# A change to a kernel

A Trainium2 kernel in Tile. Each change is traced through the code before it is run; then its result is given, and at the end why.

## The inputs

From the reference program:

~~~python
D_MODEL = 1024
BATCH = 1
SEQ = 256
DEPTH = 2
CTX_LEN = 256
GRID_W = 64
ATTN_HEADS = 8
ATTN_KV_HEADS = 2
HEAD_DIM = 64
WINDOW = 128
WBLOCK = 128
ROPE_THETA = 10000.0
HG_HEADS = 4
HG_DK = 128
HG_DV = 128
HG_CHUNK = 64
N_EXPERTS = 16
EXPERT_FF = 1024
CAPACITY_FACTOR = 2
N_MOD = 6
LN_EPS = 1e-6
DEEPNORM_ALPHA = (2 * DEPTH) ** 0.25
DEEPNORM_BETA = (8 * DEPTH) ** -0.25
ATTN_Q_DIM = ATTN_HEADS * HEAD_DIM
ATTN_KV_DIM = ATTN_KV_HEADS * HEAD_DIM
HG_K_DIM = HG_HEADS * HG_DK
HG_V_DIM = HG_HEADS * HG_DV
IN_SIZES = (ATTN_Q_DIM, ATTN_KV_DIM, ATTN_KV_DIM, HG_K_DIM, HG_K_DIM, HG_K_DIM, HG_V_DIM, HG_V_DIM, D_MODEL, D_MODEL)
IN_DIM = sum(IN_SIZES)
kernel_name = 'hybrid_swa_hgrn2_ecmoe_diffusion_block'
_drawn_inputs = setup_inputs
def setup_inputs(seed: int = 0) -> dict:
    key = jax.random.key(seed)
    ks = jax.random.split(key, 24)
    f32 = jnp.float32
    def nrm(k, shape, scale):
        return jax.random.normal(k, shape, f32) * scale
    D = D_MODEL
    return {
        'x': nrm(ks[0], (BATCH, SEQ, D), 1.0),
        'c': nrm(ks[1], (BATCH, D), 1.0),
        'ctx': nrm(ks[2], (BATCH, CTX_LEN, D), 1.0),
        'c_ctx': nrm(ks[3], (D,), 1.0),
        'w_mod': nrm(ks[4], (DEPTH, D, N_MOD * D), D ** -0.5),
        'b_mod': nrm(ks[5], (DEPTH, N_MOD * D), 0.02),
        'w_in': nrm(ks[6], (DEPTH, D, IN_DIM), D ** -0.5),
        'attn_sink': nrm(ks[7], (DEPTH, ATTN_HEADS), 1.0),
        'hgrn_lb_fw': nrm(ks[8], (DEPTH, HG_K_DIM), 0.5),
        'hgrn_lb_bw': nrm(ks[9], (DEPTH, HG_K_DIM), 0.5),
        'hgrn_norm_g': 1.0 + nrm(ks[10], (DEPTH, HG_V_DIM), 0.02),
        'w_branch_attn': nrm(ks[11], (DEPTH, ATTN_Q_DIM, D), DEEPNORM_BETA * ATTN_Q_DIM ** -0.5),
        'w_branch_hgrn': nrm(ks[12], (DEPTH, HG_V_DIM, D), DEEPNORM_BETA * HG_V_DIM ** -0.5),
        'w_out': nrm(ks[13], (DEPTH, D, D), DEEPNORM_BETA * D ** -0.5),
        'w_router': nrm(ks[14], (DEPTH, D, N_EXPERTS), D ** -0.5),
        'w_gate': nrm(ks[15], (DEPTH, N_EXPERTS, D, EXPERT_FF), D ** -0.5),
        'w_up': nrm(ks[16], (DEPTH, N_EXPERTS, D, EXPERT_FF), D ** -0.5),
        'w_down': nrm(ks[17], (DEPTH, N_EXPERTS, EXPERT_FF, D), DEEPNORM_BETA * EXPERT_FF ** -0.5),
        'ln_g': 1.0 + nrm(ks[18], (DEPTH, 2, D), 0.02),
        'ln_b': nrm(ks[19], (DEPTH, 2, D), 0.02),
    }
def setup_inputs(seed=0):
    import zlib
    import numpy as np
    out = dict(_drawn_inputs(seed))
    spreads = {}
    factors = {'ctx': 10.899,
     'b_mod': 4.84,
     'attn_sink': 48.417,
     'hgrn_lb_fw': 22.03,
     'hgrn_lb_bw': 8.0,
     'hgrn_norm_g': 34.956}
    for name, (base, spread) in spreads.items():
        noise = np.random.default_rng([zlib.crc32(name.encode()), seed]).standard_normal(out[name].shape)
        drawn = base * np.exp(spread * noise) if base else spread * noise
        out[name] = jnp.asarray(drawn.astype(out[name].dtype))
    for name, factor in factors.items():
        out[name] = (out[name] * factor).astype(out[name].dtype)
    return out
~~~

## The kernel

This version passes the check below. Parts that the changes do not touch are left out, as marked.

~~~python
import itertools
import math
from contextlib import ExitStack
import numpy as np
import concourse.bass as bass
import concourse.tile as tile
from concourse import mybir
from concourse._compat import with_exitstack
F32 = mybir.dt.float32
F32R = mybir.dt.float32r
I32 = mybir.dt.int32
AF = mybir.ActivationFunctionType
ALU = mybir.AluOpType
AX = mybir.AxisListType
PSUM = bass.MemoryType.PSUM
D = 1024
KT = D // 128
DEPTH = 2
HEADS = 8
DH = 64
NE = 16
CAP = 32
FF = 1024
HH = 4
IN_DIM = 5376
EPS = 1e-6
ALPHA = (2 * DEPTH) ** 0.25
O_QA, O_KA, O_VA, O_QH, O_ZF, O_ZB, O_IH, O_GH, O_GA, O_GB = (
    0, 512, 640, 768, 1280, 1792, 2304, 2816, 3328, 4352)
C_ID, C_ROT, C_COS, C_SIN, C_WM, C_TRI, C_ONE, C_IOTA, C_SEL, C_SUM, C_END = (
    0, 128, 256, 512, 768, 1024, 1152, 1280, 1312, 1408, 1424)
NEG = -1.0e30
PRI = 100
CH = 150
SPOTS = 24
LATE = (8, 8)
WMP = 12
AHEAD = (2, 7)
EARLY = ((7,),(7,))
# ... lines 40 to 75 left out
def _dram(t, offset, pattern):
    return bass.AP(tensor=t.tensor, offset=t.offset + offset, ap=pattern)
def _view(t, offset, pattern):
    return bass.AP(tensor=t.tensor, offset=t.offset + offset, ap=[list(t.ap[0])] + pattern)
class HL:
    def __init__(self, hi, lo):
        self.hi, self.lo = hi, lo
    def __getitem__(self, k):
        return HL(self.hi[k], self.lo[k])
@with_exitstack
def tile_kernel(ctx, tc, x, c, ctx_in, c_ctx, w_mod, b_mod, w_in, attn_sink, lb_fw, lb_bw, norm_g,
                w_br_a, w_br_h, w_out, w_router, w_gate, w_up, w_down, ln_g, ln_b, cst_d, msk_d, out):
    nc = tc.nc
    mm = nc.tensor.matmul
    def pool(stack, name, bufs=1, **kw):
        return stack.enter_context(tc.tile_pool(name=name, bufs=bufs, reuse_waits="tile", **kw))
    P = pool(ctx, "P")
    T = pool(ctx, "T")
    PS = ctx.enter_context(tc.tile_pool(name="PS", bufs=1, space=PSUM))
    def ps(tag, bufs):
        return PS.tile([128, 512], F32, name=tag, tag=tag, bufs=bufs)
    def acc():
        return ps("acc", 2)
    def tr():
        return ps("tr", 1)
    def hsb():
        return ps("hs", 1)
    def ob():
        return ps("o", 1)
    def mdb():
        return ps("md", 1)
    turn = [0]
    def tr3():
        turn[0] += 1
        return (tr, hsb, mdb)[turn[0] % 3]()
    def scb():
        return ps("sc", 2)
    def t2(name, tag="t2", bufs=2):
        return T.tile([128, 512], F32, name=name, tag=tag, bufs=bufs)
    def te(name):
        return t2(name, "te", 2)
    def tp(name):
        return t2(name, "tp", 1)
    def in_order(chain, ins):
        if chain:
            tc.add_manual_dep(ins.ins, chain[0].ins.name,
                              mybir.DependencyInfo(mybir.DependencyClass.NoSync, mybir.DependencyReason.DATA),
                              reason="order")
        chain[:] = [ins]
    def mm3(p, a, b, start, stop, **kw):
        mm(p, a.hi, b.hi, start=start, stop=False, **kw)
        mm(p, a.hi, b.lo, start=False, stop=False, **kw)
        mm(p, a.lo, b.hi, start=False, stop=stop, **kw)
# ... lines 129 to 132 left out
    cst = P.tile([128, C_END], F32, name="cst")
    in_order(first, nc.sync.dma_start(cst[:, :128], cst_d[:, :128]))
    ident = cst[:, C_ID:C_ID + 128]
    nhalf = P.tile([128, 8], F32, name="nhalf")
    nc.gpsimd.memset(nhalf, -0.5)
    neg = P.tile([128, 1], F32, name="neg")
    nc.gpsimd.memset(neg, -1.0)
    pt = tr()
    nc.tensor.transpose(pt[:, :16], crow, ident[:16, :16])
    ccol = P.tile([128, 16], F32, name="ccol")
    nc.vector.tensor_copy(ccol, pt[:, :16])
    scol = P.tile([128, KT, 32], F32, name="scol")
    nc.gpsimd.memset(scol, 0.0)
    sg = P.tile([128, 16], F32, name="sg")
# ... lines 147 to 149 left out
    msk = P.tile([128, 6, 32], I32, name="msk")
    nc.gpsimd.dma_start(msk.rearrange("p b c -> p (b c)"), msk_d)
    sink = P.tile([128, DEPTH, HEADS], F32, name="sink")
# ... lines 153 to 156 left out
    pt = ob()
    nc.tensor.transpose(pt[:, :24], rows, ident[:24, :24])
    cols = P.tile([128, 24], F32, name="cols")
    nc.vector.tensor_copy(cols, pt[:, :24])
    ng = cols[:, 16:24]
    lbc = P.tile([128, 2, HH], F32, name="lbc")
    olb = P.tile([128, 2, HH], F32, name="olb")
    lt = P.tile([128, 4, 2, HH], F32, name="lt")
# ... lines 165 to 176 left out
    MT = {l: P.tile([128, 12, 4, 2], F32, name=f"modT{l}") for l in range(DEPTH)}
    BM = P.tile([128, DEPTH, 12, 4], F32, name="bmod")
    brow = t2("brow")[:96, :128]
    nc.gpsimd.dma_start(brow, _dram(b_mod, 0, [[128, 96], [1, 128]]))
    pt = ob()
    nc.tensor.transpose(pt[:, :96], brow, ident[:96, :96])
    nc.vector.tensor_copy(BM.rearrange("p l q m -> p (l q m)"), pt[:, :96])
    for sec in (1, 4):
        v = BM[:, :, 2 * sec:2 * sec + 2]
        nc.vector.tensor_scalar(v, v, 1.0, None, op0=ALU.add)
    def mod_cols(l, pm, a, q0, dq, ns):
        nc.vector.tensor_copy(a, pm[:, 0:256])
        pt = mdb()
        for m in range(2):
            nc.tensor.transpose(pt[:, 128 * m:128 * m + 128], a[:, 128 * m:128 * m + 128], ident)
        pv = pt[:, 0:256].rearrange("p (m q j r) -> p q j m r", m=2, q=2, j=2)
        for s in range(ns):
            for q in range(2):
                nc.vector.tensor_tensor(MT[l][:, q0 + dq * q, :, s].rearrange("p (j m) -> p j m", j=2), pv[:, q, :, :, s],
                                        BM[:, l, q0 + dq * q].rearrange("p (j m) -> p j m", j=2), op=ALU.add)
    def mod_first(M0, g):
        pm = mdb()
        for k in range(KT):
            w = M0.tile([128, 1024], F32, name="wmod", bufs=8)
            in_order(first, nc.sync.dma_start(w.rearrange("p (a n) -> p a n", a=2),
                                              _dram(w_mod, k * 128 * 6 * D + 512 * g, [[6 * D, 128], [D, 2], [1, 512]])))
            for j in range(4):
                mm(pm[32 * j:32 * j + 32, 0:256], scol[:, k, :], w[:, 256 * j:256 * j + 256],
                   start=(k == 0), stop=(k == KT - 1))
        mod_cols(0, pm, t2("row")[:, 0:256], g, 2, 2)
    def mod_steps(l, q0, ns):
        state = {}
        def load(k, md):
            w = md.tile([128, 1024], F32, name="wmod", tag="wmod", bufs=2)
            ins = nc.sync.dma_start(w, _dram(w_mod, l * D * 6 * D + k * 128 * 6 * D + 512 * q0, [[6 * D, 128], [1, 1024]]))
            if first:
                in_order(first[:], ins)
            state[k] = w
        def work(k, md):
            if k == 0:
                state["p"] = mdb()
            pm, w = state["p"], state.pop(k)
            for j in range(4):
                mm(pm[32 * j:32 * j + 32, 0:256], scol[:, k, :], w[:, 256 * j:256 * j + 256],
                   start=(k == 0), stop=(k == KT - 1))
            if k < KT - 1:
                return
            mod_cols(l, pm, md.tile([128, 256], F32, name="mrow", tag="mrow", bufs=1), q0, 1, ns)
        return [(lambda md, k=k: load(k, md), lambda md, k=k: work(k, md)) for k in range(KT)]
    def mcol(l, sec, k, s):
        return MT[l][:, 2 * sec + k // 4, k % 4, s:s + 1]
    def bcast_rows(l, sec, dst, S, after=()):
        for s in range(S):
            for h in range(2):
                p = tr3()
                for m in range(4):
                    ins = nc.tensor.transpose(p[:, 128 * m:128 * m + 128],
                                              MT[l][:, 2 * sec + h, m, s:s + 1].to_broadcast([128, 128]), ident)
                    if after:
                        in_order(list(after), ins)
                nc.scalar.copy(dst[:, s, 512 * h:512 * h + 512], p)
    pows = []
    def ln_stats(src, n):
        st = T.tile([128, 2, 6], F32, name="st", tag="st" + n, bufs=2)
        mv = T.tile([128, 3], F32, name="mv", tag="mv" + n, bufs=3)
        for h in range(2):
            nc.vector.bn_stats(st[:, h], src[:, 512 * h:512 * h + 512])
        nc.vector.bn_aggr(mv[:, 0:2], st)
        nc.vector.tensor_scalar(mv[:, 2:3], mv[:, 1:2], EPS, None, op0=ALU.add)
        pows.append(nc.gpsimd.tensor_tensor(mv[:, 2:3], mv[:, 2:3], nhalf[:, 0:1], op=ALU.pow))
        return mv[:, 0:1], mv[:, 2:3]
    def ln_plain(dst, src, act=False):
        mu, r = ln_stats(src, "p")
        if act:
            m = T.tile([128, 1], F32, name="mr", tag="mr", bufs=2)
            nc.gpsimd.tensor_tensor(m, mu, r, op=ALU.mult)
            pows.append(nc.gpsimd.tensor_tensor(m, m, neg, op=ALU.mult))
            nc.scalar.activation(dst, src, AF.Identity, bias=m, scale=r)
        else:
            nc.vector.tensor_scalar(dst, src, mu, r, op0=ALU.subtract, op1=ALU.mult)
    def ln_params(l, i, dst, after=None):
        for d, src in zip(dst, (ln_g, ln_b)):
            if after:
                in_order(after, nc.sync.dma_start(d, _dram(src, (2 * l + i) * D, [[0, 128], [1, D]])))
            else:
                nc.gpsimd.dma_start(d, _dram(src, (2 * l + i) * D, [[0, 128], [1, D]]))
    def ln_affine(dst, src, lnp, share=False):
        mu, r = ln_stats(src, "a")
        nc.vector.scalar_tensor_tensor(dst, src, mu, lnp[0], op0=ALU.subtract, op1=ALU.mult)
        if share:
            nc.scalar.mul(dst, dst, r)
            nc.gpsimd.tensor_add(dst, dst, lnp[1])
        else:
            nc.vector.scalar_tensor_tensor(dst, dst, r, lnp[1], op0=ALU.mult, op1=ALU.add)
    def transposed(xh, s, k, sink_fn, p):
        for j in range(2):
            for i in range(2):
                nc.tensor.transpose(p[:, 256 * j + 128 * i:256 * j + 128 * i + 128],
                                    xh(2 * s + i)[:, 128 * (k + j):128 * (k + j) + 128], ident)
        for j in range(2):
            sink_fn(k + j, p[:, 256 * j:256 * j + 256], j)
    def modulate(eng, o, i, l, sec_sh, sec_sc, k, s):
        if eng:
            nc.vector.tensor_scalar(o, i, mcol(l, sec_sc, k, s), mcol(l, sec_sh, k, s), op0=ALU.mult, op1=ALU.add)
        else:
            nc.scalar.activation(o, i, AF.Identity, bias=mcol(l, sec_sh, k, s), scale=mcol(l, sec_sc, k, s))
    def to_uT(l, uT, xh, streams, banks=None, ks=range(0, KT, 2)):
        for k in ks:
            for s in streams:
                u = te("u")
                def sink_fn(kk, p, j):
                    modulate(j, u[:, 256 * j:256 * j + 256], p, l, 0, 1, kk, s)
                transposed(xh, s, k, sink_fn, banks[(k // 2 + 2 * s) % 4]() if banks else (tr, hsb, scb, scb, ob, acc)[(k + s) % 6]())
                d = uT[:, k:k + 2, 256 * s:256 * s + 256]
                uv = u.rearrange("p (a b) -> p a b", a=2)
                nc.scalar.copy(d.hi, uv)
                sub = nc.vector.tensor_sub(d.lo, uv, d.hi)
        return sub
    XX = []
    ready = []
    sX, sZ = ExitStack(), ExitStack()
    def new_X():
        for i, v in enumerate((x, ctx_in)):
            XP = pool(sX if i else ctx, f"X{i}", side="right")
            xt = XP.tile([128, 2, D], F32, name=f"X{i}")
            nc.gpsimd.dma_start(xt, _dram(v, 0, [[D, 128], [128 * D, 2], [1, D]]))
            XX.extend(xt[:, j, :] for j in range(2))
        return XX
    def xh_first(s0):
        L = pool(s0, "L0")
        xh0 = L.tile([128, 4, D], F32, name="xh0")
        for t in range(4):
            xi = L.tile([128, D], F32, name="xi", bufs=4)
            nc.scalar.dma_start(xi, (x if t < 2 else ctx_in)[0, 128 * (t % 2):128 * (t % 2) + 128, :])
            ln_plain(xh0[:, t, :], xi)
        return lambda t: xh0[:, t, :]
    def front(l, fillers, X=None, finish=None):
        last = l == DEPTH - 1
        S = 1 if last else 2
        NT = 2 * S
        TQ = 128 * NT
        wbase = l * D * IN_DIM
        st = ExitStack()
        HLp = pool(st, f"HL{l}")
        RW = pool(st, f"RW{l}")
        WM = pool(st, f"WM{l}")
        sU, sC = ExitStack(), ExitStack()
        def raw(name):
            return RW.tile([128, 2048], F32, name=name, tag="raw", bufs=3 if last else 2)
        todo = [0, 0]
        ahead = AHEAD[l]
        late = fillers[len(fillers) - LATE[l]:]
        fillers = fillers[:len(fillers) - LATE[l]]
        nfill = len(fillers)
        behind = []
        def filler(f):
            if f:
                f[0](WM)
                behind.append(f[1])
            if len(behind) > 0 or not f and behind:
                behind.pop(0)(WM)
        def fill():
            todo[0] += 1
            while fillers and todo[1] * SPOTS < (todo[0] - 2) * nfill:
                filler(fillers.pop(0))
                todo[1] += 1
        H = pool(st, f"H{l}")
        U = pool(sU, f"U{l}")
        attnT = H.tile([128, 4, TQ], F32, name="attnT", tag="attnT")
        hgT = H.tile([128, 4, TQ], F32, name="hgT")
        qT = H.tile([128, 4, TQ], F32, name="qT", tag="qT")
        uT = HL(*(U.tile([128, KT, 512], F32R, name="uT" + n) for n in "hl"))
        def split(w, k, Z=None, busy=None):
            n = w.shape[1]
            hi = (Z or HLp).tile([128, 2048], F32R, name="wh", tag="wh", bufs=2)[:, :n]
            lo = (Z or HLp).tile([128, 2048], F32R, name="wl", tag="wl", bufs=2)[:, :n]
            for i, eng in enumerate((nc.gpsimd if busy else nc.vector, nc.gpsimd)):
                r = slice(n // 2 * i, n // 2 * i + n // 2)
                nc.scalar.copy(hi[:, r], w[:, r])
                ins = eng.tensor_sub(lo[:, r], w[:, r], hi[:, r])
                if busy:
                    in_order([busy], ins)
            return HL(*(v.rearrange("p (k n) -> p k n", k=k) for v in (hi, lo)))
        def cols_tile(*segs, busy=None):
            fill()
            w = raw("win")
            wv = w.rearrange("p (k n) -> p k n", k=KT)
            o = 0
            for off, n in segs:
                ins = nc.sync.dma_start(wv[:, :, o:o + n], _dram(w_in, wbase + off, [[IN_DIM, 128], [128 * IN_DIM, KT], [1, n]]))
                in_order(first[:], ins)
                o += n
            return split(w, KT, None, busy)
        def fm(w, j, n, p=None):
            p = acc() if p is None else p
            for k in range(KT):
                mm3(p[:, :n], w[:, k, 128 * j:128 * j + 128], uT[:, k, 0:n], k == 0, k == KT - 1)
            return p
        def hg_q(h, w, j):
            p = fm(w, j, TQ)
            q = C.tile([128, TQ], F32, name="qraw", bufs=2)
            sgt = t2("sgt")
            nc.scalar.activation(sgt[:, :TQ], p[:, :TQ], AF.Sigmoid)
            nc.vector.tensor_mul(q, p[:, :TQ], sgt[:, :TQ])
            return q
        def hg_z(h, d, w, j, K, F):
            p = fm(w, j, 512)
            nc.scalar.activation(F[:, d], p, AF.Sigmoid)
            nc.scalar.activation(K[:, d], p, AF.Sigmoid, scale=-1.0)
            if l > 0:
                dd = 1 - d
                nc.vector.tensor_scalar(F[:, d], F[:, d], olb[:, dd, h:h + 1], lbc[:, dd, h:h + 1],
                                        op0=ALU.mult, op1=ALU.add)
                nc.vector.tensor_scalar(K[:, d], K[:, d], olb[:, dd, h:h + 1], None, op0=ALU.mult)
        def hg_chain(h, q, K, F):
            Q = C.tile([128, 2, TQ], F32, name="Q")
            Dg = C.tile([128, NT, 32], F32, name="Dg")
            AT = C.tile([128, NT, 128], F32, name="AT", bufs=2)
            A1 = C.tile([128, S, 2, 128], F32, name="A1")
            A2 = C.tile([128, 2, 256], F32, name="A2")
            def mask(i):
                return msk[:, i, None, :].to_broadcast([128, NT, 32])
            def sums(Pr, sel, p, start, stop):
                pr = Pr.rearrange("p (t b u) -> p b t u", b=4, u=32)
                for b in range(4):
                    mm(p[32 * b:32 * b + 32, 0:32 * NT].rearrange("p (t u) -> p t u", u=32),
                       cst[:, C_SEL + 32 * sel:C_SEL + 32 * sel + 32], pr[:, b], start=start, stop=stop)
            def take(i, p):
                pv = p[:, :32 * NT].rearrange("p (t u) -> p t u", u=32)
                if i == 0:
                    nc.vector.tensor_tensor(Dg, pv, mask(0), op=ALU.mult)
                else:
                    nc.vector.copy_predicated(Dg, mask(i), pv)
# ... lines 410 to 417 left out
            def update(m):
                f, nf = Fm[0], 512 // m
                if m < 128:
# ... lines 421 to 425 left out
                    fn = C.tile([128, 2, nf // 2], F32, name=f"F{2 * m}")
# ... lines 427 to 447 left out
            for i, m in ((3, 4), (4, 8), (5, 16)):
                KM = tp("KM")[:, :TQ]
# ... lines 450 to 502 left out
        def hg_out(h, A, ihv):
# ... lines 504 to 514 left out
            hg = C.tile([128, TQ], F32, name="hg")
            nc.scalar.activation(hg, p[:, :TQ], AF.Square)
            r = T.tile([128, 4], F32, name="hr", tag="hr", bufs=2)[:, :NT]
# ... lines 518 to 524 left out
            nc.vector.scalar_tensor_tensor(hgT[:, h, :], p[:, :TQ], ng[:, 4 * l + h:4 * l + h + 1], hgT[:, h, :],
                                           op0=ALU.mult, op1=ALU.mult)
        def rope(dst, praw):
            qr = t2("qr")
            nc.scalar.copy(qr[:, 0:256], praw)
            p = tr()
            mm(p[:, :256], cst[:, C_ROT:C_ROT + 128], qr[:, 0:256], start=True, stop=True)
            nc.vector.tensor_tensor(qr[:, 256:512], p[:, :256], cst[:, C_SIN:C_SIN + 256], op=ALU.mult)
            nc.gpsimd.tensor_mul(qr[:, 0:256], qr[:, 0:256], cst[:, C_COS:C_COS + 256])
            nc.vector.tensor_add(dst, qr[:, 0:256], qr[:, 256:512])
        def attention(s, i2, qT, kT, va):
# ... lines 536 to 540 left out
            for g in range(2):
                eT = C.tile([128, 4, 4, 128], F32, name="eT")
                for i in range(4):
# ... lines 544 to 551 left out
                    v4 = T.tile([128, 6], F32, name="v4", tag="v4", bufs=4)
# ... lines 553 to 574 left out
        def chains():
            nonlocal C, kT, va, ihv
            C = pool(sC, f"C{l}")
            kT = C.tile([128, 4, 512], F32, name="kT")
            va = C.tile([128, 4, 128], F32, name="va")
            ihv = C.tile([128, 4, 512], F32, name="ihv")
        def blk_gate(h, w, j):
            p = fm(w, j, TQ)
            nc.scalar.activation(hgT[:, h, :], p[:, :TQ], AF.Sigmoid)
            nc.vector.tensor_mul(hgT[:, h, :], hgT[:, h, :], p[:, :TQ])
        def blk_ka(w, j):
            p = fm(w, j, 512)
            kr = t2("kr")
            rope(kr[:, 0:256], p[:, 0:256])
            nc.scalar.copy(kr[:, 256:512], p[:, 256:512])
            for g in range(2):
                for h in range(2):
                    (nc.scalar.copy if h else nc.vector.tensor_copy)(kT[64 * h:64 * h + 64, 2 * g + h, :],
                                                                     kr[64 * g:64 * g + 64, :])
        def blk_va(w, j):
            p = fm(w, j, 512)
            vr = t2("vr")
            nc.scalar.copy(vr, p)
            pt = tr()
            for t in range(4):
                nc.tensor.transpose(pt[:, 128 * t:128 * t + 128], vr[:, 128 * t:128 * t + 128], ident)
            nc.vector.tensor_copy(va.rearrange("p a b -> p (a b)"), pt)
        def blk_qa(i, w, j):
            p = fm(w, j, TQ)
            rope(qT[:, i, 0:256], p[:, 0:256])
            if S == 2:
                nc.scalar.copy(qT[:, i, 256:512], p[:, 256:512])
        def blk_ih(j, w):
            for t in range(4):
                p = acc()
                for k in range(KT):
                    mm3(p[:, :256], uT[:, k, 128 * t:128 * t + 128], w[:, k, :], k == 0, k == KT - 1)
                nc.scalar.copy(ihv[:, t, 256 * j:256 * j + 256], p[:, :256])
        def head_in(h):
            K = C.tile([128, 2, 512], F32, name="K", bufs=2)
            F = C.tile([128, 2, 512], F32, name="F", bufs=2)
# ... lines 616 to 622 left out
            with tc.high_priority(offset=CH):
                A = hg_chain(h, q, K, F)
            blk_gate(h, w, 1)
            return A
        def kv_in():
            nc.gpsimd.memset(kT[64:128, 0:4:2, :], 0.0)
            nc.gpsimd.memset(kT[0:64, 1:4:2, :], 0.0)
            w = cols_tile((O_KA, 256))
            blk_ka(w, 0)
            blk_va(w, 1)
        def q_in(i):
            w = cols_tile((O_QA + 256 * i, 256), busy=marks[i] if marks else None)
            for j in range(2):
                blk_qa(2 * i + j, w, j)
        def ih_in(i):
            blk_ih(i, cols_tile((O_IH + 256 * i, 256)))
# ... lines 639 to 656 left out
        def gate(b, n2):
            w = cols_tile(((O_GA, O_GB)[b] + 128 * n2, 256))
            for j in range(2):
                p = fm(w, j, TQ)
                v = H.tile([128, TQ], F32, name="sgs", tag="sgs", bufs=2 * ahead)
                nc.scalar.activation(v, p[:, :TQ], AF.Sigmoid)
                sgs[b, n2 + j] = v
        order = [(b, n2) for n2 in range(0, KT, 2) for b in range(2)]
        pending = list(order)
        def next_gate():
            gate(*pending.pop(0))
        att = lambda s, i: attention(s, i, qT, kT, va) if s < S else None
        A = {}
# ... lines 670 to 719 left out
        X = X or new_X()
        TG = TQ // 2
        yin = {}
        for g in (1, 0):
            Y = pool(sR, f"Y{g}{l}", side="right")
            yin[g] = HL(*(Y.tile([128, KT, TG], F32R, name="yin" + n) for n in "hl"))
        sG = ExitStack()
        G = pool(sG, f"G{l}", side="right")
        ah = []
        for b, src in enumerate((attnT, hgT)):
            v = HL(G.tile([128, 4, TQ], F32R, name=f"ah{b}h"),
                   H.tile([128, 4, TQ], F32R, name=f"ah{b}l", tag=("qT", "attnT")[b]))
# ... lines 732 to 736 left out
        def branch(b, n2):
# ... lines 738 to 742 left out
            for j in range(2):
                p = acc()
                for i in range(4):
                    mm3(p[:, :TQ], w[:, i, 128 * j:128 * j + 128], ah[b][:, i, :], i == 0, i == 3)
                y = te("y")[:, :TQ] if b else t2("y")[:, :TQ]
                nc.vector.tensor_mul(y, sgs[b, n2 + j], p[:, :TQ])
                if b == 0:
                    ys[j] = y
                else:
                    nc.gpsimd.tensor_add(y, ys[j], y)
                    for g in range(2):
                        yg, d = y[:, TG * g:TG * g + TG], yin[g][:, n2 + j, :]
                        nc.scalar.copy(d.hi, yg)
                        nc.vector.tensor_sub(d.lo, yg, d.hi)
        wo = {}
        def out_w(h, kh):
            w = raw("wo")
            nc.sync.dma_start(w.rearrange("p (k n) -> p k n", k=4),
                              _dram(w_out, l * D * D + 512 * kh * D + 512 * h, [[D, 128], [128 * D, 4], [1, 512]]))
            wo[h, kh] = split(w, 4, None if h else WO)
        for i, bn in enumerate(order):
            if 0 < i <= len(order) - ahead:
                next_gate()
                if i == len(order) - ahead:
                    sU.close()
                    WO = pool(st, f"WO{l}")
# ... lines 769 to 772 left out
        for h in range(2):
            for kh in range(2):
                if (h, kh) not in wo:
                    out_w(h, kh)
        while fillers or behind:
            filler(fillers.pop(0) if fillers else None)
        g1b = raw("g1b").rearrange("p (s n) -> p s n", s=2)
        bcast_rows(l, 2, g1b, S)
        lnp = raw("lnp").rearrange("p (s n) -> p s n", s=2)
        lnp = (lnp[:, 0, :], lnp[:, 1, :])
        ln_params(l, 0, lnp)
        for t, h in ((0, 0), (1, 0), (0, 1), (1, 1), (2, 0), (3, 0), (2, 1), (3, 1)) if S == 2 else ((0, 0), (0, 1), (1, 0), (1, 1)):
            p = acc()
            hs = slice(512 * h, 512 * h + 512)
            g, o = divmod(128 * t, TG)
            for k in range(KT):
                mm3(p, yin[g][:, k, o:o + 128], wo[h, k // 4][:, k % 4, :], k == 0, k == KT - 1)
            nc.vector.tensor_mul(p, p, g1b[:, t // 2, hs])
            nc.vector.scalar_tensor_tensor(X[t][:, hs], X[t][:, hs], ALPHA, p, op0=ALU.mult, op1=ALU.add)
            if h:
                ln_affine(X[t], X[t], lnp)
        while late or behind:
            filler(late.pop(0) if late else None)
        return X, sR, st
    def moe(l, X, M, slots):
        last = l == DEPTH - 1
        S = 1 if last else 2
        NT = 2 * S
        loads = []
        def eload(src, e):
            ts = []
            for h in range(4):
                w = next(slots)()
                w = w.rearrange("p (k n) -> p k n", k=2)
                in_order(loads, nc.sync.dma_start(w, _dram(src, (l * NE + e) * D * FF + 256 * h * FF, [[FF, 128], [128 * FF, 2], [1, FF]])))
                ts.append(w)
            return ts
        def wrow(ts, k):
            return ts[k // 2][:, k % 2]
        xh, xs = M["xh"], M["xs"]
        wr = tp("wr").rearrange("p (s k e) -> p s k e", s=2, k=KT)
        wraw = t2("wraw")[:, :KT * 32].rearrange("p (k e) -> p k e", e=32)
        nc.gpsimd.memset(wraw, 0.0)
        nc.gpsimd.dma_start(wraw[:, :, 0:NE], _dram(w_router, l * D * NE, [[NE, 128], [128 * NE, KT], [1, NE]]))
        pl = tr()
        bcol = T.tile([128, 2], F32, name="bcol", tag="bcol")
        for s in range(S):
            for h in range(2):
                nc.gpsimd.tensor_tensor(wr[:, s, 4 * h:4 * h + 4], wraw[:, 4 * h:4 * h + 4],
                                        MT[l][:, 8 + h, :, s, None].to_broadcast([128, 4, 32]), op=ALU.mult)
            for k in range(KT):
                j = k % 4
                mm(pl[32 * j:32 * j + 32, s:s + 1], wraw[:, k], MT[l][:, 6 + k // 4, j, s:s + 1], start=(k == j), stop=(k > j))
        nc.vector.tensor_copy(bcol[:, 0:S], pl[:, 0:S])
        iota = cst[:, None, None, C_IOTA:C_IOTA + CAP].to_broadcast([128, 2, 4, CAP])
        def route(s):
            pb = hsb if s else tr
            pl = pb()
            aff = T.tile([128, 2, NE], F32, name="aff", tag="aff", bufs=2)
            wk = t2("wk")[:NE, :]
            afT, wk = wk[:, 0:256], wk[:, 256:512]
            for i in range(2):
                t = 2 * s + i
                ln_plain(xh[:, t, :], X[t], i == 0)
                for h in range(2):
                    p = scb()
                    for m in range(4):
                        nc.tensor.transpose(p[:, 128 * m:128 * m + 128], xh[:, t, 512 * h + 128 * m:512 * h + 128 * m + 128], ident)
                    u = te("u2")
                    (nc.vector.tensor_copy if h else nc.scalar.copy)(u, p)
                    for m in range(4):
                        mm(pl[32 * m:32 * m + 32, 128 * i:128 * i + 128], wr[:, s, 4 * h + m], u[:, 128 * m:128 * m + 128],
                           start=(h == 0), stop=(h == 1))
                lT = te("lT")[:, :128]
                nc.vector.tensor_scalar(lT, pl[:, 128 * i:128 * i + 128], bcol[:, s:s + 1], None, op0=ALU.add)
                o = pl[:, 256 + NE * i:256 + NE * i + NE]
                mm(o, lT, cst[:, C_SUM:C_SUM + NE], start=True, stop=True)
                r4 = T.tile([128, 4], F32, name="r4", tag="r4", bufs=2)
                nc.vector.tensor_reduce(r4[:, 0:1], o, axis=AX.X, op=ALU.max, negate=True)
                nc.scalar.activation(aff[:, i], o, AF.Exp, bias=r4[:, 0:1], accum_out=r4[:, 1:2])
                nc.vector.reciprocal(r4[:, 2:3], r4[:, 1:2])
                nc.vector.tensor_scalar(aff[:, i], aff[:, i], r4[:, 2:3], None, op0=ALU.mult)
                pt = ob()
                nc.tensor.transpose(pt[:NE, :128], aff[:, i, :], ident)
                nc.vector.tensor_copy(afT[:, 128 * i:128 * i + 128], pt[:NE, :128])
            mx = T.tile([NE, 8], F32, name="mx", tag="mx", bufs=2)
            cur = afT
            for _ in range(CAP // 8):
                nc.vector.max(mx, cur)
                nc.vector.match_replace(wk, mx, cur, -1.0)
# ... lines 863 to 865 left out
            nc.vector.tensor_mul(wk, wk, afT)
            pt = pb()
            for i in range(2):
                nc.tensor.transpose(pt[:, NE * i:NE * i + NE], wk[:, 128 * i:128 * i + 128], ident[:NE, :NE])
            mk = T.tile([128, 2, NE], F32, name="mk", tag="mk", bufs=2)
            return aff, mk, pt[:, :2 * NE].rearrange("p (i e) -> p i e", i=2)
        OHs = {}
        def onehot(gi, s):
            if s == 0:
                OHs[gi % 2] = late["OH"] if gi % 2 else OH
            mk = rt[s][1 if gi else 2]
            nc.vector.tensor_tensor(OHs[gi % 2][:, 2 * s:2 * s + 2], iota,
                                    mk[:, :, 4 * gi:4 * gi + 4, None].to_broadcast([128, 2, 4, CAP]), op=ALU.is_equal)
            if gi == 0:
                nc.vector.tensor_copy(*rt[s][1:])
        def weights(gi, s):
            OW = t2("OW")[:, :256].rearrange("p (i e c) -> p i e c", i=2, c=CAP)
            nc.gpsimd.tensor_tensor(OW, OHs[gi % 2][:, 2 * s:2 * s + 2],
                                    rt[s][0][:, :, 4 * gi:4 * gi + 4, None].to_broadcast([128, 2, 4, CAP]), op=ALU.mult)
            pt = tr3()
            for i in range(2):
                nc.tensor.transpose(pt[:, 128 * i:128 * i + 128], OW[:, i].rearrange("p e c -> p (e c)"), ident)
            nc.vector.tensor_copy(M["oT"][:, s, :], pt[:, :256])
        def gather(gi, s, after=()):
            for k4 in range(0, KT, 4):
                p = tr3() if gi else (ob, acc)[k4 // 4]()
                for k in range(k4, k4 + 4):
                    for i in range(2):
                        t = 2 * s + i
                        ins = mm(p[:, 128 * (k - k4):128 * (k - k4) + 128], xh[:, t, 128 * k:128 * k + 128],
                                 OHs[gi % 2][:, t].rearrange("p e c -> p (e c)"), start=(i == 0), stop=(i == 1))
                        if after:
                            in_order(list(after), ins)
                for k in range(k4, k4 + 4):
                    modulate(k % 2, xs[:, k, :, 32 * s:32 * s + 32],
                             p[:, 128 * (k - k4):128 * (k - k4) + 128].rearrange("p (e c) -> p e c", c=CAP), l, 3, 4, k, s)
        rt = []
        for s in range(S):
            with tc.high_priority(offset=PRI):
                rt.append(route(s))
        OH = tp("OH")[:, :256 * S].rearrange("p (t e c) -> p t e c", e=4, c=CAP)
        for s in range(S):
            onehot(0, s)
            gather(0, s)
        def combine(gi, s):
            for t in range(2 * s, 2 * s + 2):
                for hh in range(2):
                    hs = slice(512 * hh, 512 * hh + 512)
                    p = tr3() if gi < 3 or s == 0 else (scb, hsb)[hh]()
                    mm(p, M["oT"][:, s, 128 * (t % 2):128 * (t % 2) + 128], Y[:, s, hs], start=True, stop=True)
                    if gi == 0:
                        ins = nc.vector.scalar_tensor_tensor(X[t][:, hs], X[t][:, hs], ALPHA, p, op0=ALU.mult, op1=ALU.add)
                    else:
                        ins = nc.vector.tensor_add(X[t][:, hs], X[t][:, hs], p)
                    if ready:
                        in_order(list(ready), ins)
        G = 2 if S == 2 else 4
        MW = 128 // G
        NW = FF // G
        NB = NW // 128
        for gi in range(4):
            for e4 in range(4):
                e = 4 * gi + e4
                wg = eload(w_gate, e)
                wu = eload(w_up, e)
                wd = eload(w_down, e)
                pg, pu = acc(), acc()
                for w, p in ((wg, pg), (wu, pu)):
                    for k in range(KT):
                        for j in range(G):
                            ins = mm(p[MW * j:MW * j + MW, :NW], xs[:, k, e4, :], wrow(w, k)[:, NW * j:NW * j + NW],
                                     start=(k == 0), stop=(k == KT - 1))
                    if e == 0 and w is wg:
                        begun = [ins]
                if e4 == 3 and gi < 3:
                    for s in range(S):
                        onehot(gi + 1, s)
                        gather(gi + 1, s, begun)
                h = t2("h")[:, :NW]
                nc.scalar.activation(h, pg[:, :NW], AF.Silu)
                nc.vector.tensor_mul(h, h, pu[:, :NW])
                pt = scb()
                for m in range(NB):
                    nc.tensor.transpose(pt[:, 128 * m:128 * m + 128], h[:, 128 * m:128 * m + 128], ident)
                hT = t2("hT")[:, :NW]
                nc.scalar.copy(hT, pt[:, :NW])
                py = ob()
                for kt in range(KT):
                    j, m = kt // NB, kt % NB
                    for dj in range(G):
                        mm(py[MW * dj:MW * dj + MW, :NW], hT[:, 128 * m + MW * j:128 * m + MW * j + MW],
                           wrow(wd, kt)[:, NW * dj:NW * dj + NW], start=(kt == 0), stop=(kt == KT - 1))
                if e == 0:
                    late = M["late"]()
                    Y, g2 = late["Y"], late["g2"]
                    p = tr3()
                    for dj in range(G):
                        for s in range(S):
                            r = MW * dj + 32 * s
                            for m in range(NB):
                                q = NB * dj + m
                                ins = mm(p[r:r + 32, 128 * m:128 * m + 128], MT[l][:, 10 + q // 4, q % 4, s:s + 1].to_broadcast([128, 32]),
                                         ident, start=True, stop=True, skip_group_check=True)
                                in_order(list(begun), ins)
                    nc.scalar.copy(g2, p[:, :NW])
                if e4 == 1:
                    for s in range(S):
                        weights(gi, s)
                for dj in range(G):
                    for s in range(S):
                        r = MW * dj + 32 * s
                        o = Y[32 * e4:32 * e4 + 32, s, NW * dj:NW * dj + NW]
                        nc.vector.tensor_tensor(o, py[r:r + 32, :NW], g2[r:r + 32], op=ALU.mult)
            if gi < 3:
                for s in range(S):
                    combine(gi, s)
        lnp = M["lnp"]()
        ln_params(l, 1, lnp, loads)
        def finish(s):
            combine(3, s)
            for t in range(2 * s, 2 * s + 2):
                ln_affine(X[t], X[t], lnp)
        return finish
    fillers = []
    for q0 in (4, 6, 8, 10):
        fillers += mod_steps(0, q0, 2)
    for q0 in (0, 2):
        fillers += mod_steps(1, q0, 2)
    X, sR, st = front(0, fillers)
    sR.close()
    st.close()
    def moe_pools(l, st, S, zones, right=()):
        M, slots, once = {}, [], []
        shapes = {"xh": [2 * S, D], "OH": [2 * S, 4, CAP], "xs": [KT, 4, 32 * S], "oT": [S, 256], "pad": [1280]}
        rest = {"g2": [256 * S], "OH": [2 * S, 4, CAP], "Y": [S, D]}
        parts = []
        for z, names in enumerate((right,) + zones if right else zones):
            Z = pool(sZ, f"ZR{l}", side="right") if names is right else pool(st, f"Z{l}{z}")
            for n in names:
                if isinstance(n, int):
                    for i in range(n):
                        w = 2304 if z == 2 + (right != ()) else 2048
                        slots.append(lambda Z=Z, i=i, w=w: Z.tile([128, w], F32, name=f"w{i}", tag=f"w{i}")[:, :2048])
                elif n not in shapes:
                    once.append(lambda Z=Z, n=n: Z.tile([128, 2048], F32, name="w" + n, tag=n))
                    parts.append((n, lambda Z=Z, n=n: Z.tile([128, 2048], F32, name=n, tag=n)))
                else:
                    M[n] = Z.tile([128] + shapes[n], F32, name=n, tag=n)
                    if n == ("xh" if l else "xs"):
                        M["lnp"] = lambda Z=Z, n=n: (lambda v: (v[:, 0], v[:, 1]))(Z.tile([128, 2, D], F32, name="lnp", tag=n))
        def late():
            got = {}
            for names, new in parts:
                t, o = new(), 0
                for n in names.split():
                    w = math.prod(rest[n])
                    got[n] = t[:, o:o + w]
                    if len(rest[n]) == 2:
                        got[n] = got[n].rearrange("p (a b) -> p a b", a=rest[n][0])
                    elif len(rest[n]) == 3:
                        got[n] = got[n].rearrange("p (a b c) -> p a b c", a=rest[n][0], b=rest[n][1])
                    o += w
            return got
        M["late"] = late
        return M, slots, once
    with ExitStack() as st:
        M, s, once = moe_pools(0, st, 2, ([4], [2], [1], [3], ["g2 OH", 3], ["xh", 3]), ("Y", "xs", "oT"))
        a, b, c = s[7:10] + s[13:16], s[10:13], s[0:6]
        d = a + b[:2] + c[2:6] + b[2:] + c[:2]
        finish = moe(0, XX, M, itertools.chain(a, once[1:], b, once[:1], c,
                                               itertools.cycle(d[:WMP] + s[6:7] + d[WMP:])))
    X, sR, st = front(1, sum((mod_steps(1, q0, 1) for q0 in (4, 6, 8, 10)), []), XX, finish)
    sR.close()
    st.close()
    with ExitStack() as st:
        M, s, once = moe_pools(1, st, 1, ([4], [3], [1], ["xh", "xs", "oT", "pad", 1], [4], [4], [1], [1], ["Y g2 OH"]))
        moe(1, XX, M, itertools.cycle(s[13:17] + s[7:9] + s[17:19] + s[9:13] + s[0:7]))(0)
    for t in range(2):
        nc.sync.dma_start(out[0, 128 * t:128 * t + 128, :], XX[t])
_INS = ['x', 'c', 'ctx', 'c_ctx', 'w_mod', 'b_mod', 'w_in', 'attn_sink', 'hgrn_lb_fw', 'hgrn_lb_bw',
        'hgrn_norm_g', 'w_branch_attn', 'w_branch_hgrn', 'w_out', 'w_router', 'w_gate', 'w_up', 'w_down',
        'ln_g', 'ln_b']
_OUTS = [((1, 256, 1024), 'float32')]
def kernel(**inputs):
# ... lines 1050 to 1053 left out
    from concourse.bass_utils import run_bass_kernel_spmd as _run
    nc = _bacc.Bacc("TRN2", target_bir_lowering=False, num_devices=1)
    arrays, args = {}, []
    named = [(n, _np.ascontiguousarray(inputs[n])) for n in _INS]
    cst, msk = _shape_tables()
    named += [("cst", cst), ("msk", msk)]
    for name, a in named:
        arrays[f"in_{name}_dram"] = a
        args.append(nc.dram_tensor(f"in_{name}_dram", a.shape, _mybir.dt.from_np(a.dtype), kind="ExternalInput").ap())
    for i, (shape, dtype) in enumerate(_OUTS):
        dt = _mybir.dt.from_np(_np.dtype(dtype))
        args.append(nc.dram_tensor(f"out_{i}_dram", shape, dt, kind="ExternalOutput").ap())
    with _tile.TileContext(nc, schedule_with_timeline_sim=True) as tc:
        tile_kernel(tc, *args)
    r = _run(nc, [arrays], core_ids=[0])
# ... lines 1069 to 1071 left out
~~~

## The check

Each version is built for the chip and then run in the instruction-level simulator with its race detector on. The run must end, and the outputs must be finite and agree with the reference within bounds. A version can fail by a data race, a semaphore race, a deadlock, NaN or inf, wrong values, a read of memory that it has not written, or a refusal by the build. The simulator fills memory that was never written with NaN and refuses most reads of bytes that still belong to an earlier tile. Tile gives a tile its slot at its first write; tiles of one tag take their slots in the order in which the code first writes them, while other ready work may be reordered; a deadlock over slots is found when the kernel is built. The race detector takes semaphore waits and drains, with what follows from them, as order. Queue order serves between TensorE's matmuls and transposes, except in the row-tile case below; on another engine it does not order a compute instruction's write after an earlier compute instruction's read, whatever the distance. It also counts as data races, when nothing orders them, two engines on one PSUM bank and 32-partition quadrant, reads included; two matmuls from different row tiles of one tiling mode into one bank and quadrant; and two Pool instructions in which different Q7 cores both read or both write the same 16 partitions, the cores being counted from each operand's start partition. A wait on an engine's compute instruction covers its earlier compute instructions. Most reads of SBUF or PSUM bytes last written under another tensor's name are refused, padding included.

## Change 1, to the kernel above

~~~diff
--- before.py
+++ after.py
@@ -240,7 +240,7 @@
         st = T.tile([128, 2, 6], F32, name="st", tag="st" + n, bufs=2)
         mv = T.tile([128, 3], F32, name="mv", tag="mv" + n, bufs=3)
         for h in range(2):
-            nc.vector.bn_stats(st[:, h], src[:, 512 * h:512 * h + 512])
+            nc.vector.bn_stats(st[:, h], src[h] if isinstance(src, list) else src[:, 512 * h:512 * h + 512])
         nc.vector.bn_aggr(mv[:, 0:2], st)
         nc.vector.tensor_scalar(mv[:, 2:3], mv[:, 1:2], EPS, None, op0=ALU.add)
         pows.append(nc.gpsimd.tensor_tensor(mv[:, 2:3], mv[:, 2:3], nhalf[:, 0:1], op=ALU.pow))
@@ -262,7 +262,12 @@
                 nc.gpsimd.dma_start(d, _dram(src, (2 * l + i) * D, [[0, 128], [1, D]]))
     def ln_affine(dst, src, lnp, share=False):
         mu, r = ln_stats(src, "a")
-        nc.vector.scalar_tensor_tensor(dst, src, mu, lnp[0], op0=ALU.subtract, op1=ALU.mult)
+        if isinstance(src, list):
+            for h in range(2):
+                hs = slice(512 * h, 512 * h + 512)
+                nc.vector.scalar_tensor_tensor(dst[:, hs], src[h], mu, lnp[0][:, hs], op0=ALU.subtract, op1=ALU.mult)
+        else:
+            nc.vector.scalar_tensor_tensor(dst, src, mu, lnp[0], op0=ALU.subtract, op1=ALU.mult)
         if share:
             nc.scalar.mul(dst, dst, r)
             nc.gpsimd.tensor_add(dst, dst, lnp[1])
@@ -810,7 +815,7 @@
         def wrow(ts, k):
             return ts[k // 2][:, k % 2]
         xh, xs = M["xh"], M["xs"]
-        wr = tp("wr").rearrange("p (s k e) -> p s k e", s=2, k=KT)
+        wr = M["oT"].rearrange("p s (k e) -> p s k e", k=KT)
         wraw = t2("wraw")[:, :KT * 32].rearrange("p (k e) -> p k e", e=32)
         nc.gpsimd.memset(wraw, 0.0)
         nc.gpsimd.dma_start(wraw[:, :, 0:NE], _dram(w_router, l * D * NE, [[NE, 128], [128 * NE, KT], [1, NE]]))
@@ -843,7 +848,7 @@
                     for m in range(4):
                         mm(pl[32 * m:32 * m + 32, 128 * i:128 * i + 128], wr[:, s, 4 * h + m], u[:, 128 * m:128 * m + 128],
                            start=(h == 0), stop=(h == 1))
-                lT = te("lT")[:, :128]
+                lT = tp("lT")[:, :128]
                 nc.vector.tensor_scalar(lT, pl[:, 128 * i:128 * i + 128], bcol[:, s:s + 1], None, op0=ALU.add)
                 o = pl[:, 256 + NE * i:256 + NE * i + NE]
                 mm(o, lT, cst[:, C_SUM:C_SUM + NE], start=True, stop=True)
@@ -886,6 +891,15 @@
             for i in range(2):
                 nc.tensor.transpose(pt[:, 128 * i:128 * i + 128], OW[:, i].rearrange("p e c -> p (e c)"), ident)
             nc.vector.tensor_copy(M["oT"][:, s, :], pt[:, :256])
+            if gi == 3 and s == 0:
+                O4 = t2("O4").rearrange("p (i j c) -> p i j c", i=2, c=CAP)[:, :, 0:4]
+                pt = tr3()
+                for i in range(2):
+                    nc.gpsimd.tensor_copy(O4[:, i], OW[:, i, 3:4].to_broadcast([128, 4, CAP]))
+                    nc.tensor.transpose(pt[:, 128 * i:128 * i + 128], O4[:, i].rearrange("p j c -> p (j c)"), ident)
+                o4 = te("o4")[:, :256]
+                nc.vector.tensor_copy(o4, pt[:, :256])
+                end.append(o4)
         def gather(gi, s, after=()):
             for k4 in range(0, KT, 4):
                 p = tr3() if gi else (ob, acc)[k4 // 4]()
@@ -919,6 +933,24 @@
                         ins = nc.vector.tensor_add(X[t][:, hs], X[t][:, hs], p)
                     if ready:
                         in_order(list(ready), ins)
+        end = []
+        def end_begin():
+            for t in range(2):
+                for hh in range(2):
+                    hs = slice(512 * hh, 512 * hh + 512)
+                    p = (tr, hsb, mdb, scb)[2 * t + hh]()
+                    mm(p, ident, X[t][:, hs], start=True, stop=False, skip_group_check=True)
+                    mm(p, M["oT"][:96, 0, 128 * t:128 * t + 128], Y[:96, 0, hs], start=False, stop=False, skip_group_check=True)
+                    end.append(p)
+        def end_last(py):
+            Yl = t2("Yl")[:, :NW]
+            nc.vector.tensor_tensor(Yl, py[:, :NW], g2, op=ALU.mult)
+            for t in range(2):
+                for dj in range(G):
+                    hh, o = divmod(NW * dj, 512)
+                    r = MW * dj
+                    mm(end[1 + 2 * t + hh][:, o:o + NW], end[0][r:r + 32, 128 * t:128 * t + 128], Yl[r:r + 32],
+                       start=False, stop=True, skip_group_check=True)
         G = 2 if S == 2 else 4
         MW = 128 // G
         NW = FF // G
@@ -941,6 +973,8 @@
                     for s in range(S):
                         onehot(gi + 1, s)
                         gather(gi + 1, s, begun)
+                if e == 15:
+                    end_begin()
                 h = t2("h")[:, :NW]
                 nc.scalar.activation(h, pg[:, :NW], AF.Silu)
                 nc.vector.tensor_mul(h, h, pu[:, :NW])
@@ -971,8 +1005,10 @@
                 if e4 == 1:
                     for s in range(S):
                         weights(gi, s)
+                if e == 15:
+                    end_last(py)
                 for dj in range(G):
-                    for s in range(S):
+                    for s in range(e == 15, S):
                         r = MW * dj + 32 * s
                         o = Y[32 * e4:32 * e4 + 32, s, NW * dj:NW * dj + NW]
                         nc.vector.tensor_tensor(o, py[r:r + 32, :NW], g2[r:r + 32], op=ALU.mult)
@@ -982,9 +1018,10 @@
         lnp = M["lnp"]()
         ln_params(l, 1, lnp, loads)
         def finish(s):
-            combine(3, s)
+            if s:
+                combine(3, s)
             for t in range(2 * s, 2 * s + 2):
-                ln_affine(X[t], X[t], lnp)
+                ln_affine(X[t], X[t] if s else end[1 + 2 * t:3 + 2 * t], lnp)
         return finish
     fillers = []
     for q0 in (4, 6, 8, 10):
@@ -1031,7 +1068,7 @@
     with ExitStack() as st:
         M, s, once = moe_pools(0, st, 2, ([4], [2], [1], [3], ["g2 OH", 3], ["xh", 3]), ("Y", "xs", "oT"))
         a, b, c = s[7:10] + s[13:16], s[10:13], s[0:6]
-        d = a + b[:2] + c[2:6] + b[2:] + c[:2]
+        d = a + b[:1] + c[1:6] + b[1:] + c[:1]
         finish = moe(0, XX, M, itertools.chain(a, once[1:], b, once[:1], c,
                                                itertools.cycle(d[:WMP] + s[6:7] + d[WMP:])))
     X, sR, st = front(1, sum((mod_steps(1, q0, 1) for q0 in (4, 6, 8, 10)), []), XX, finish)
~~~

### Trace

1. Hunks in order.
- `ln_stats`: `bn_stats` may take a list `src`, two PSUM tiles.
- `ln_affine`: for a list, one `scalar_tensor_tensor` per half, PSUM input `src[h]`, writing `dst[:, hs]`.
- `wr` becomes a view of `M["oT"]` instead of a `tp` tile.
- `lT` moves from tag `te` (2 slots) to tag `tp` (1 slot).
- `weights` at `gi == 3, s == 0`: new `O4` (tag `t2`), Pool broadcast copies, two transposes into `tr3()`, `o4` (tag `te`), appended as `end[0]`.
- `end_begin`: four PSUM tiles (`tr`, `hs`, `md`, `sc`), two matmuls each. `end_last`: `Yl` (tag `t2`), matmuls from partition slices into those banks.
- Both are called at `e == 15`; the `Y` write skips `s = 0` there.
- `finish(0)` drops `combine(3, 0)` and normalises from `end[...]`.
- `d` is reordered for the layer 0 weight slots.

2. `wr` shape and lifetime. `oT` is `[128, S, 256]` and 256 = KT·32, so the view is `[128, S, 8, 32]`. The Pool loop writes `wr[:, s, 4h:4h+4]` for every s and h before `route` reads it. `weights(0, s)` later overwrites the same tile, and Tile tracks that write after the router matmuls. Same tensor name throughout, so no foreign bytes are read.

3. `lT` on `tp`. Order of first writes: `lT` for (s, i) = (0,0), (0,1), (1,0), (1,1), then `OH = tp("OH")`. Each `lT` is read only by `mm(o, lT, ...)` directly after it, which needs no later `tp` tile. `OH` is written after all `route` calls, so the single slot passes along without a cycle.

4. The list `d`. `c[1:6] + c[:1]` covers all six of `c`; `b[:1] + b[1:]` covers all three of `b`; with `a` (6) the length stays 15. `d[:12] + s[6:7] + d[12:]` gives 16 distinct slots against 12 loads per expert. The first chain ends with c0..c5, and the cycle reaches c1 at position 7. The reuse distance from c1 (second of `c`) is 4 + 7 + 1 = 12 loads, so the earlier tenant belongs to an earlier expert, whose matmuls need no later load.

5. `O4` operand. The view `p (i j c)` with i = 2, c = 32 gives j = 8; the slice keeps j 0:4, so `O4[:, i]` is 128 contiguous columns at offset 256·i. The Pool copy writes all 128 before the transpose; both operands are SBUF and start at partition 0. The transpose puts expert 15's weights (index 3 of group 3) on each 32-partition group of `pt`, tokens along columns 128·i. `o4` takes `pt[:, :256]`, all written. `OW` and `O4` are live together in the two `t2` slots; `hT` of e = 13 is freed by its `py` matmuls, which depend on neither.

6. Index of `end`. `weights(3, 0)` runs at e = 13, so `end[0] = o4`; `end_begin` at e = 15 appends `end[1..4]` = tr, hs, md, sc for (t, hh) = (0,0), (0,1), (1,0), (1,1). `end[1 + 2*t + hh]` and `end[1 + 2*t:3 + 2*t]` match that.

7. Reads in `end_begin`. `Y[:96, 0, hs]` was written for e4 = 0, 1, 2 of group 3; `M["oT"][:96, 0, ...]` by `weights(3, 0)`. The first matmul has `start=True` over 128 partitions × 512 columns, so all bits of the bank are set, and the later `start=False` matmuls add. Sum: X + experts 12..14 + expert 15, equal to the removed `tensor_add`.

8. PSUM slots during e = 15. Held: tr, hs, md, one sc. `pt = scb()` takes the second sc slot, `py = ob()` and `acc` are free tags; `gather` is not called as gi = 3. No cycle inside the expert.

9. Can `finish` deadlock in layer 0? `combine(3, 1)` uses `(scb, hsb)[hh]()`. The `hs` slot is held by `end[2]` until `finish(0)` reads it, and md and one sc are held while `front(1)` starts. The calls of `finish` inside `front` are left out, so this is not decided by the printed lines.

10. `end_last`, layer 1 (S = 1, G = 4, MW = 32, NW = 256). For t = 0:
- dj = 0: hh = 0, o = 0, r = 0, into `end[1][:, 0:256]`
- dj = 1: hh = 0, o = 256, r = 32, into `end[1][:, 256:512]`
- dj = 2: hh = 1, o = 0, r = 64, into `end[2][:, 0:256]`
- dj = 3: hh = 1, o = 256, r = 96, into `end[2][:, 256:512]`

t = 1 repeats this on `end[3]`, `end[4]`. Operands `end[0][r:r + 32, ...]` and `Yl[r:r + 32]` have K = 32 and both start at r, which is a legal tile row. The Trainium skill, "TensorE: Matmul & The Clock Gate", states that the start partition of the operands sets the row tile and that such matmuls run concurrently. So dj = 0 and dj = 1 are row tiles 0 and 32 of one tiling mode (32 rows, 128 columns), writing one bank on all four quadrants.

11. Does anything order dj = 0 and dj = 1? They are adjacent on TensorE. No other engine's instruction lies between them in the data flow: both wait only for `Yl`, written once before the loop. There is no `in_order` call, and that helper adds only a NoSync edge. Two TensorE instructions in one PSUM tile get queue order from Tile, and the check excludes queue order across row tiles. Disjoint columns give no relief: the Trainium skill, "PSUM — Partial Sum Buffer", says different row tiles may not reach one bank together, that this raises the collision error, and that guarding goes by bank and quadrant, not address. The pair is unordered on every schedule.

12. `end_last`, layer 0 (G = 2, MW = 64, NW = 512). dj = 0: r = 0, hh = 0; dj = 1: r = 64, hh = 1. With t = 0, 1 each of the four banks receives one K = 32 matmul, so no two row tiles of that mode share a bank. The earlier `end_begin` matmuls have K = 128 and K = 96 from partition 0, a different tiling mode. Layer 0 is clear of step 11.

13. `Yl` and the final norm. `g2` is written on all 128 partitions in both layers (r = 0, 32, 64, 96), `py[:, :NW]` likewise; one PSUM input. `bn_stats` and `scalar_tensor_tensor` each take a single PSUM tensor, on VectorE only. In layer 1 `range(True, 1)` is empty, and `Y[96:128, 0]` is no longer read after group 2.

14. Weighing. Values, indices and written-before-read checks close. The slot question of step 9 rests on lines left out and is only possible. The row-tile pair of steps 10 and 11 is certain and is met at layer 1, e = 15, t = 0, dj = 1. The forecast is a data race in the form of a PSUM bank conflict on `end[1]`.

Verdict before the run: it fails with a data race (chance of passing: 10 in 100).

### Result

The version failed with a data race.

~~~text
PsumBankConflict: PSUM bank conflict (core 0): PE WRITE(tr_12371) and the earlier PE WRITE(tr_12371) both use PSUM bank 0, partitions 0-31, and nothing orders them: the earlier instruction is PE instruction #7248 and engine PE is only synchronized with PE instructions through #7247. PSUM collision: two Tensor Engine matmuls from different row tiles (stationary operands at SBUF partitions 0 and 32, tiling mode 32x128) write the same PSUM bank quadrant (partitions 0-127 and 0-127) without ordering. The PE array runs different row tiles of one tiling mode concurrently; on trn2 this is NRT error 1004 (PSUM_COLLISION) at 4 or more fp32 columns per matmul and silently wrong sums at 1-2 columns.
Prior Instruction I-12426 :  PE Matmult wait:S[DVE_49]>=1383 out=[dt.float32@tr_12371_set:[[512, 128], [1, 256]]] in=[dt.float32@Yl_12424_set:[[512, 32], [1, 256]], dt.float32@o4_12140_set:[[512, 32], [1, 128]]] start_tensor_calc=False stop_tensor_calc=True tile_size=(32, 128) tile_position=(0, 0) 
Current Instruction I-12427 :  PE Matmult out=[dt.float32@tr_12371_set+256:[[512, 128], [1, 256]]] in=[dt.float32@Yl_12424_set+16384:[[512, 32], [1, 256]], dt.float32@o4_12140_set+16384:[[512, 32], [1, 128]]] start_tensor_calc=False stop_tensor_calc=True tile_size=(32, 128) tile_position=(32, 0)  update:S[PE_49]+=2
~~~

## Trying a fix

Steps 10 and 11 found it: I-12426 and I-12427, row tiles 0 and 32 of mode 32x128, both write `end[1]` (`tr_12371`). A repair must give each bank one row tile; shifting partitions in the `Yl` evacuation does so and keeps the PSUM accumulation.

~~~diff
--- before.py
+++ after.py
@@ -944,11 +944,13 @@
                     end.append(p)
         def end_last(py):
-            Yl = t2("Yl")[:, :NW]
-            nc.vector.tensor_tensor(Yl, py[:, :NW], g2, op=ALU.mult)
+            Yl = t2("Yl")
+            for dj in range(G):
+                hh, o = divmod(NW * dj, 512)
+                r = MW * dj
+                nc.vector.tensor_tensor(Yl[64 * hh:64 * hh + 32, o:o + NW], py[r:r + 32, :NW], g2[r:r + 32], op=ALU.mult)
             for t in range(2):
-                for dj in range(G):
-                    hh, o = divmod(NW * dj, 512)
-                    r = MW * dj
-                    mm(end[1 + 2 * t + hh][:, o:o + NW], end[0][r:r + 32, 128 * t:128 * t + 128], Yl[r:r + 32],
+                for hh in range(2):
+                    r = 64 * hh
+                    mm(end[1 + 2 * t + hh], end[0][r:r + 32, 128 * t:128 * t + 128], Yl[r:r + 32],
                        start=False, stop=True, skip_group_check=True)
         G = 2 if S == 2 else 4
~~~

In both layers each of the four `end` banks now gets exactly one K = 32 matmul, from row 0 for `hh` = 0 and row 64 for `hh` = 1. `end[0]` holds expert 15's weights in every group, and all 512 columns of the read `Yl` rows are written. The partition shift follows the existing `Y` evacuation. No tile is added. What remains is a later fault in the final norm that the first one hid, which seems unlikely. Chance of passing: 88 in 100.

The patched version passed the check.

The run confirms that one row tile per `end` bank passes the whole check, outputs included; the patched version was not run on a chip. The patch cures the fault and adds no order. It gives up the single multiply: `Yl` now takes four in layer 1 and two in layer 0. "A repair must give each bank one row tile" is too strong: a real wait between the two matmuls would also serve.

## Why change 1 failed

The rule comes from the message and the Trainium skill, "PSUM — Partial Sum Buffer", which agree: different row tiles of one tiling mode may not write one bank and quadrant together, whatever the columns. `end_last` is new. The `combine(3, 0)` that it replaces together with `end_begin` contracts over all 128 partitions, and the `py` matmuls share a bank as column tiles on different quadrants. At 256 fp32 columns per matmul, a trn2 chip would raise error 1004 where the two overlap.

The trace in hindsight. Steps 10 and 11 decided it and hold. Step 9 rested on left-out calls of `finish`; the build found no deadlock, and the patched version ran to the end with the same `end` slots. Step 12 took the K = 96 matmul to have another tiling mode; no run reported a conflict there. The failing run did not compare the values of step 7. The run of the patched version did, with `end_begin` unchanged, and they agreed.

To carry over. When a change adds matmuls whose operands are partition slices such as `[r:r + 32]`, list the row start and the PSUM tile of each one for every layer's constants. Two row starts of one tiling mode into one bank and quadrant are a race even on disjoint columns unless a wait or an explicit drain orders them; TensorE queue order does not.
